# A change to a kernel

A Trainium2 kernel in raw Bass. Each change is traced through the code before it is run; then its result is given, and at the end why.

## The inputs

From the reference program:

~~~python
D_MODEL = 1024
BATCH = 1
SEQ = 256
DEPTH = 2
N_MEM = 256
HEAD_DIM = 64
MIX_WIDTH = D_MODEL
MEM_HEADS = 4
MEM_WIDTH = MEM_HEADS * HEAD_DIM
MAIN_WIDTH = MIX_WIDTH - MEM_WIDTH
SB_HEADS = MAIN_WIDTH // HEAD_DIM
CONV_WIDTH = 3
D_FF = -(-8 * D_MODEL // (3 * 256)) * 256
N_A_LAYERS = DEPTH // 2
N_B_LAYERS = DEPTH - N_A_LAYERS
BLOCK_Q = 128
EPS = 1e-6
CHUNK = 64
N_META = 16
Q_BLOCK = 128
N_MIXERS = 3
NEG_INF = -1e30
REL_BUCKETS = 32
REL_MAX_DIST = 128
REL_HEADS = 16
D_FF_2 = 2816
A_HEADS = 8
A_HD = 64
A_VD = 2 * A_HD
B_HEADS = 16
B_Q_RANK = 256
B_KV_RANK = 256
B_VD = 64
IDX_HEADS = 8
IDX_DIM = 64
TOPK_MAX = 256
C_Q_HEADS = 16
C_KV_HEADS = 2
C_GROUP = C_Q_HEADS // C_KV_HEADS
C_HD = 64
WINDOW = 128
WINDOW_CHUNKS = -(-WINDOW // CHUNK)
C_BEHIND = WINDOW_CHUNKS * CHUNK
_drawn_inputs = setup_inputs
def setup_inputs(seed=0):
    out = dict(first_inputs(seed))
    for name, value in second_inputs(seed + 1).items():
        if name != "x":
            out[name + "_2"] = value
    return out
def setup_inputs(seed=0):
    import zlib
    import numpy as np
    out = dict(_drawn_inputs(seed))
    spreads = {}
    factors = {'kv_norm': 2.742, 'mem_norm': 5.979, 'b_q_norm_2': 8.0}
    for name, (base, spread) in spreads.items():
        noise = np.random.default_rng([zlib.crc32(name.encode()), seed]).standard_normal(out[name].shape)
        drawn = base * np.exp(spread * noise) if base else spread * noise
        out[name] = __import__('jax').numpy.asarray(drawn.astype(out[name].dtype))
    for name, factor in factors.items():
        out[name] = (out[name] * factor).astype(out[name].dtype)
    return out
~~~

## The kernel

This version passes the check below. Parts that the changes do not touch are left out, as marked.

~~~python
from contextlib import ExitStack
import numpy as np
import concourse.bass as bass
from concourse import mybir
F32 = mybir.dt.float32
F32R = mybir.dt.float32r
ACT = mybir.ActivationFunctionType
ALU = mybir.AluOpType
AX = mybir.AxisListType
P = 128
D = 1024
KT = D // P
SEQ = 256
META = 16
TOK = META + SEQ
REAL = slice(META, TOK)
# ... lines 17 to 19 left out
HD = 64
# ... lines 21 to 28 left out
SLOT = 3 * KT * P
# ... lines 30 to 43 left out
G_CONV, G_LATENT, G_BQ = 104, 122, 126
# ... lines 45 to 47 left out
        self.name, self.count, self.dmas, self.size, self.first = name, count, dmas, size, None
# ... lines 49 to 73 left out
def two_blocks(nc, A, out):
    st, chunks = plan()
    ctx = ExitStack()
    def sb(name, shape, dt=F32, where=ctx):
        return where.enter_context(nc.sbuf_tensor(name, shape, dt))
    def sem(name):
        return ctx.enter_context(nc.semaphore(name))
    with ctx:
# ... lines 82 to 90 left out
        w_hi = [sb(f"w_hi{s}", [P, SLOT], F32R) for s in range(2)]
        w_lo = [sb(f"w_lo{s}", [P, SLOT], F32R) for s in range(2)]
        rstd, lnv, ssq, sq = sb("rstd", [P, TOK]), sb("lnv", [P, TOK]), sb("ssq", [P, TOK]), sb("sq", [P, 2, TOK])
        ident, ones, halves, tri = (sb(n, [P, P]) for n in ("ident", "ones", "halves", "tri"))
        eps, gains, small = sb("eps", [P, 1]), sb("gains", [P, P + KT]), sb("small", [P, 4])
# ... lines 96 to 98 left out
        with ExitStack() as one:
# ... lines 100 to 102 left out
            with ExitStack() as ph:
                act1_hi, act1_lo = sb("act1_hi", [P, FT, SEQ], F32R, ph), sb("act1_lo", [P, FT, SEQ], F32R, ph)
                gate1, up1 = sb("gate1", [P, 2, SEQ], F32, ph), sb("up1", [P, 2, SEQ], F32, ph)
            with ExitStack() as ph:
                xin, memin = sb("xin", [P, 2, D], F32, ph), sb("memin", [P, 2, D], F32, ph)
                metain = sb("metain", [META, D], F32, ph)
                vecs, vecs2 = sb("vecs", [P, P], F32, ph), sb("vecs2", [4, P], F32, ph)
            with ExitStack() as ph:
                qkv = sb("qkv", [P, 2, 3, SEQ], F32, ph)
                cu, cy = sb("cu", [P, 2, SEQ + 2], F32, ph), sb("cy", [P, 2, SEQ], F32, ph)
                vn, pm, ptm = sb("vn", [P, 2, P], F32, ph), sb("pm", [P, 4, MEM], F32, ph), sb("ptm", [P, 2, 2 * SEQ], F32, ph)
                nm1, sm1, rs1 = (sb(n, [P, 4], F32, ph) for n in ("nm1", "sm1", "rs1"))
                zm, sl = (sb(n, [P, 2, 384], F32, ph) for n in ("zm", "sl"))
                spl_hi, spl_lo = (sb(n, [P, 2, 384], F32R, ph) for n in ("spl_hi", "spl_lo"))
                tri_r, ones_r = (sb(n, [P, P], F32R, ph) for n in ("tri_r", "ones_r"))
                causal = sb("causal", [P, 384], F32, ph)
                row_sq = sb("row_sq", [P, 2, D], F32, ph)
                row_sums, row_sum = sb("row_sums", [P, 2, 2], F32, ph), sb("row_sum", [P, 2], F32, ph)
                diag = sb("diag", [P, 2, 2, P], F32, ph)
                rbT, brow = sb("rbT", [HEADS, 32], F32, ph), sb("brow", [HEADS, SPAN], F32, ph)
        bias = sb("bias", [P, HEADS, LOG])
        with ExitStack() as ph:
            act2_hi, act2_lo = sb("act2_hi", [P, FT, TOK], F32R, ph), sb("act2_lo", [P, FT, TOK], F32R, ph)
            gate2, up2 = sb("gate2", [P, 2, TOK], F32, ph), sb("up2", [P, 2, TOK], F32, ph)
        with ExitStack() as ph:
            aqkv = sb("aqkv", [P, 2, 3, TOK], F32, ph)
            asq, avn = sb("asq", [P, 2, TOK], F32, ph), sb("avn", [P, 3, P], F32, ph)
            al, apd = sb("al", [P, 2, LOG], F32, ph), sb("apd", [P, LOG], F32, ph)
            anm, asm, ars = (sb(n, [P, 3, 2], F32, ph) for n in ("anm", "asm", "ars"))
            apt, apt0 = sb("apt", [P, 384], F32, ph), sb("apt0", [P, TOK], F32, ph)
# ... lines 133 to 138 stand in the diff
            lq, rq = sb("lq", [P, 4], F32, ph), sb("rq", [P, 2, 4], F32, ph)
            bpt0 = sb("bpt0", [P, 2, SEQ], F32, ph)
            with ExitStack() as sub:
                ck, cks = (sb(n, [P, 2, TOK], F32, sub) for n in ("ck", "cks"))
                qi = sb("qi", [P, 4, SEQ], F32, sub)
# ... lines 144 to 147 left out
                ckn = sb("ckn", [P, 2, TOK], F32, sub)
# ... lines 149 to 158 left out
        bank = ctx.enter_context(nc.psum_tensor("bank", [P, 8, 512], F32))
# ... lines 160 to 172 left out
        weights_used, drained = sem("weights_used"), sem("drained")
# ... lines 174 to 186 left out
        y_full, y_hi_ready, y_ready = sem("y_full"), sem("y_hi_ready"), sem("y_ready")
# ... lines 188 to 192 left out
        s_tails, s_loga, s_probs = sem("s_tails"), sem("s_loga"), sem("s_probs")
        a_sq, a_sums, a_rms, a_qk, a_vt, a_v = (sem(n) for n in ("a_sq", "a_sums", "a_rms", "a_qk", "a_vt", "a_v"))
        a_logits, a_max, a_exp, a_pd, a_turned, a_pt = (sem(n) for n in ("a_logits", "a_max", "a_exp", "a_pd", "a_turned", "a_pt"))
        a_o, a_osq, a_osum, a_orms, a_oy = (sem(n) for n in ("a_o", "a_osq", "a_osum", "a_orms", "a_oy"))
# ... lines 197 to 202 stand in the diff
        b_sq, b_sums, b_rq, b_logits, b_max, b_exp = (sem(n) for n in ("b_sq", "b_sums", "b_rq", "b_logits", "b_max", "b_exp"))
        a_padded, b_padded = sem("a_padded"), sem("b_padded")
        b_p, b_turned, b_pt, b_o = (sem(n) for n in ("b_p", "b_turned", "b_pt", "b_o"))
        out_turned, out_a, out_v, stored = sem("out_turned"), sem("out_a"), sem("out_v"), sem("stored")
# ... lines 207 to 216 left out
        def width(c):
            return c.stop - c.start
# ... lines 219 to 222 left out
        def column(t, d):
            return t[:, d:d + 1] if isinstance(d, int) else t[:, bass.ds(d, 1)]
# ... lines 225 to 239 left out
        def stats_bank(e):
            if e == 0:
                return bank[:, 7, MEM:2 * MEM]
            return bank[:, {1: 3, 6: 6}.get(e, 7), 0:width(prep_cols[e])]
        def summed(e):
            return KT * (e - 2)
        class FeedForward:
            def __init__(self, n, cols, feeds, scale, hi, lo, gate, up, act_cols):
                self.n, self.cols, self.feeds, self.scale = n, cols, feeds, scale
                self.prep = feeds - 1
                self.hi, self.lo, self.gate, self.up, self.act_cols = hi, lo, gate, up, act_cols
# ... lines 251 to 262 left out
        INDEX_BANKS, VALUE_BANKS = (5, 6, 7, 3), (2, 4, 5, 6, 7, 2)
        out_banks = [(0, 1, 2, 3, 0, 1, 2, 3), (0, 1, 2, 4, 0, 1, 2, 4), (0, 1, 2, 6, 7, 1, 2, 6), (0, 1, 3, 4, 0, 1, 3, 4)]
        SHARED = ((3, 8), range(3, MT + 4))
        GATE, UP = slice(0, KT * P), slice(KT * P, 2 * KT * P)
# ... lines 267 to 274 stand in the diff
        def output_piece(n):
            return slice(D - LAST * P, D) if n else slice(0, D - LAST * P)
        def turned_output(n, t):
            if n:
# ... lines 279 to 286 left out
        def _(sp):
            def tiles(w, lo=0, hi=None):
                w = w if hi is None else w[:, lo:hi]
# ... lines 290 to 360 left out
            def load_bias(i):
                for col, q0, rows in ((COL_A, META, P), (COL_B, META + P, P), (COL_M, 0, META)):
                    windows = bass.AP(skewed.tensor, TOK - 1 - q0, [[HEADS * SPAN - 1, rows], [SPAN, HEADS], [1, width(col)]])
                    sp.dma_start(bias[0:rows, bass.ds(2 * i, 2), col], windows[:, bass.ds(2 * i, 2), :]).then_inc(bias_in, 16)
# ... lines 365 to 408 left out
        def _(gp):
# ... lines 410 to 468 left out
            def split_uv():
                gp.wait_ge(uv_hi_ready, 1)
                gp.tensor_tensor(uv_lo[:, :, :, :], uv[:, :, :, :], uv_hi[:, :, :, :].bitcast(F32), ALU.subtract).then_inc(uv_ready, 1)
# ... lines 472 to 484 left out
            gp.tensor_tensor(w_lo[1][:, n:2 * n], raw[1][:, n:2 * n], w_hi[1][:, n:2 * n].bitcast(F32),
                             ALU.subtract).then_inc(second_rest[1], 1)
# ... lines 487 to 496 left out
            def feed_forward(f):
                with gp.Fori(0, FT // 2) as i:
                    for s in range(2):
# ... lines 500 to 502 left out
                        gp.wait_ge(drained, f.ups.first + c + 1)
                        gp.tensor_tensor(up, gate, up, ALU.mult).then_inc(act_full, 1)
                        gp.wait_ge(act_hi_ready, f.acts + c + 1)
                        gp.tensor_tensor(tile(f.lo, c, f.act_cols), up, tile(f.hi, c, f.act_cols).bitcast(F32),
                                         ALU.subtract).then_inc(act_ready, 1)
# ... lines 508 to 559 left out
            gp.tensor_tensor(w_lo[g % 2][:, 0:n], raw[g % 2][:, 0:n], w_hi[g % 2][:, 0:n].bitcast(F32), ALU.subtract).then_inc(wo2_tile, 1)
# ... lines 561 to 568 left out
            def add_squares(c):
                gp.wait_ge(drained, st["uq"].first + c + 1)
                gp.tensor_tensor(qs[:, c % 2, 0:4:2, :], qs[:, c % 2, 0:4:2, :], qs[:, c % 2, 1:4:2, :], ALU.add).then_inc(b_sq, 1)
            gp.wait_ge(i_ckn_hi, 1)
            gp.tensor_tensor(ckn_lo[:, :, :], ckn[:, :, :], ckn_hi[:, :, :].bitcast(F32), ALU.subtract).then_inc(i_ckn_lo, 1)
            gp.wait_ge(rest_ready, st["uq"].first + 1)
            split(st["uq"].first + 1, 0, st["uq"].size).then_inc(rest_ready, 1)
            for c in range(2):
# ... lines 577 to 582 stand in the diff
                    ins = gp.tensor_tensor(bias[:, 2 * c:2 * c + 2, col], bias[:, 2 * c:2 * c + 2, col], across(score[:, col], 2), ALU.add)
                ins.then_inc(i_masked, 1)
                if c == 1:
                    split(st["uq"].first + 3, 0, st["uq"].size).then_inc(rest_ready, 1)
# ... lines 587 to 595 left out
        def _(act):
# ... lines 597 to 603 left out
            def split(stage, pair, s):
# ... lines 605 to 611 left out
                act.activation(w_hi[slot][:, 0:stage.size], raw[slot][:, 0:stage.size], ACT.Copy).then_inc(head_ready, 1)
            def split_gate_and_up(ups, pair, s, g, slot):
# ... lines 614 to 618 left out
                act.activation(w_hi[slot][:, GATE], raw[slot][:, GATE], ACT.Copy).then_inc(gate_head, 1)
                act.wait_ge(landed[slot], landed_at(ups, pair, s))
                act.wait_ge(weights_used, g - 1)
                act.activation(w_hi[slot][:, UP], raw[slot][:, UP], ACT.Copy).then_inc(head_ready, 1)
# ... lines 623 to 638 left out
            def inverse_rms(e):
                c = prep_cols[e]
                act.wait_ge(stats_done, e + 1)
                act.activation(lnv[:, c], stats_bank(e), ACT.Ln, bias=eps[:, 0:1], scale=1.0 / D).then_inc(ln_done, 1)
                act.wait_ge(ln_done, e + 1)
                act.activation(rstd_m[:, c] if e == 0 else rstd[:, c], lnv[:, c], ACT.Exp, scale=-0.5).then_inc(rstd_ready, 1)
            def y_head(n, d, c, src):
                act.activation(y_hi[:, d, c], src, ACT.Copy).then_inc(y_hi_ready, 1)
            def tile_ahead(stage):
# ... lines 648 to 650 left out
                act.activation(w_hi[g % 2][:, AHEAD], raw[g % 2][:, 0:KT * P], ACT.Copy).then_inc(tile_head, 1)
# ... lines 652 to 655 left out
            def first_tile_head(c, q, signal):
                t = slice(q * KT * P, (q + 1) * KT * P)
                act.wait_ge(first_in[c][q], 16)
                act.activation(w_hi[c][:, t], raw[c][:, t], ACT.Copy).then_inc(signal, 1)
# ... lines 660 to 688 left out
            def values_turned(n):
                act.wait_ge(v_turned, n + 1)
                act.activation(vn[:, :, :], bank[:, 6, 0:2 * P].rearrange("p (a b) -> p a b", b=P), ACT.Copy).then_inc(v_ready, 1)
            def mem_chain(u, split_next=None):
# ... lines 693 to 701 left out
                act.activation(ptm[:, :, :], bank[:, 6:8, :], ACT.Copy).then_inc(m_pt, 1)
            def split_first_tile(g):
                act.wait_ge(landed[g % 2], chunks.landed[g])
                act.wait_ge(weights_used, g - 1)
                act.activation(w_hi[g % 2][:, 0:KT * P], raw[g % 2][:, 0:KT * P], ACT.Copy).then_inc(stick_head, 1)
            def split_others(g):
                t = slice(KT * P, place(g)[0].size)
                act.activation(w_hi[g % 2][:, t], raw[g % 2][:, t], ACT.Copy).then_inc(head_ready, 1)
# ... lines 710 to 718 left out
            def pair_end(n, d):
                act.wait_ge(o_done, n + 1)
                act.activation(y_hi[:, d, REAL], bank[:, 3, 0:SEQ], ACT.Copy).then_inc(y_hi_ready, 1)
            def first_mixers(layer):
                m = st[f"mem{layer}"]
                for c in range(2 + MT):
# ... lines 725 to 739 left out
                    else:
                        act.wait_ge(y_full, c - 1)
                        act.activation(y_hi[:, c - 2, REAL], cy[:, c % 2, :], ACT.Copy).then_inc(y_hi_ready, 1)
                if not layer:
                    tile_ahead(st["wo0"])
            def diff_mixer():
                first = st["diff"].first
                def head_of_output(b):
                    act.wait_ge(a_oy, b + 1)
                    act.activation(y_hi[:, b, :], oy[:, :], ACT.Copy).then_inc(y_hi_ready, 1)
                def output_tile_head(q, signal):
# ... lines 751 to 753 left out
                    act.activation(w_hi[g % 2][:, t], raw[g % 2][:, t], ACT.Copy).then_inc(signal, 1)
                for i in range(10):
                    h, b = i - 1, i - 2
                    if 0 <= h < 8:
                        act.wait_ge(a_sums, h + 1)
                        settle(act.activation(qk_norms, qk_norms, ACT.Ln, bias=eps[:, 0:1], scale=1.0 / HD))
                        act.activation(qk_norms, qk_norms, ACT.Exp, scale=-0.5).then_inc(a_rms, 1)
# ... lines 761 to 764 left out
                    if b >= 0:
                        act.wait_ge(a_turned, b + 1)
                        act.activation(apt[:, :], bank[:, 3, 0:384], ACT.Copy)
                        act.activation(apt0[0:META, :], bank[0:META, 4, 0:TOK], ACT.Copy).then_inc(a_pt, 1)
# ... lines 769 to 774 left out
                    if 0 <= h < 8:
# ... lines 776 to 779 left out
                        act.activation(avn[:, 1:3, :], bank[:, 4, P:3 * P].rearrange("p (a b) -> p a b", b=P), ACT.Copy).then_inc(a_v, 1)
# ... lines 781 to 789 left out
                    if b >= 0:
                        act.wait_ge(a_osum, b + 1)
                        settle(act.activation(oln[:, :], bank[:, 3, 0:TOK], ACT.Ln, bias=eps[:, 0:1], scale=1.0 / P))
                        act.activation(oln[:, :], oln[:, :], ACT.Exp, scale=-0.5).then_inc(a_orms, 1)
# ... lines 794 to 798 left out
            def index():
                win, uqi = st["win"].first, st["uqi"].first
                act.wait_ge(drained, win + 1)
# ... lines 802 to 804 left out
                settle(act.activation(rcq[:, 0:SEQ], bank[:, 6, 0:SEQ], ACT.Ln, bias=eps[:, 0:1], scale=1.0 / 256))
                act.activation(rcq[:, 0:SEQ], rcq[:, 0:SEQ], ACT.Exp, scale=-0.5).then_inc(i_rcq, 1)
                act.wait_ge(i_cq, 1)
                act.activation(cq_hi[:, :, :], cq[:, :, :], ACT.Copy).then_inc(i_cq_hi, 1)
                act.wait_ge(drained, win + 2)
# ... lines 810 to 813 left out
                act.activation(rkd[:, :], bank[:, 7, 0:TOK], ACT.Ln, bias=eps[:, 0:1], scale=1.0 / HD)
                settle(act.activation(rck[:, :], bank[:, 5, 0:TOK], ACT.Ln, bias=eps[:, 0:1], scale=1.0 / 256))
                act.activation(rkd[:, :], rkd[:, :], ACT.Exp, scale=-0.5)
                act.activation(rck[:, :], rck[:, :], ACT.Exp, scale=-0.5).then_inc(i_rms, 1)
                split_ahead(uqi)
                act.wait_ge(i_ckn, 1)
                act.activation(ckn_hi[:, :, :], ckn[:, :, :], ACT.Copy).then_inc(i_ckn_hi, 1)
                for h in range(8):
                    if h == 2:
# ... lines 823 to 828 stand in the diff
                    act.activation(rel[:, h % 2, :], bank[:, INDEX_BANKS[h % 4], 0:LOGB], ACT.Relu, scale=HD ** -0.5).then_inc(i_rel, 1)
            def values(n):
                act.wait_ge(i_vb, n + 1)
                if n == 0:
                    act.wait_ge(b_padded, 1)
                k, half = width(KEY_TILES[n // 2]), n % 2
                act.activation(vb[0:k, n // 2, half * 512:(half + 1) * 512], bank[0:k, VALUE_BANKS[n], :], ACT.Copy).then_inc(i_vb_out, 1)
            def pick_mixer():
                index()
                first = st["uq"].first
                banks = bank[:, 0:2, :].rearrange("p a (b q) -> p (a b) q", q=SEQ)
                values(0)
# ... lines 841 to 847 stand in the diff
                    if i == 0:
                        for n in (1, 2):
                            values(n)
                    if i >= 4:
                        act.wait_ge(b_o, i - 3)
                        act.activation(y_hi[:, i - 4, REAL], bank[:, 2, HD:HD + SEQ], ACT.Copy).then_inc(y_hi_ready, 1)
                    if 1 <= i < 9:
                        act.wait_ge(b_sums, i)
                        settle(act.activation(lq[:, :], bank[:, 5, 384:388], ACT.Ln, bias=eps[:, 0:1], scale=1.0 / 256))
                        act.activation(rq[:, (i - 1) % 2, :], lq[:, :], ACT.Exp, scale=-0.5).then_inc(b_rq, 1)
# ... lines 858 to 862 left out
                    if 2 <= i < 10:
                        c = i - 2
                        act.wait_ge(b_max, c + 1)
                        for t, col in enumerate((COL_A, COL_B)):
                            for e in range(2):
                                p = bl[:, c % 3, e, col]
# ... lines 869 to 871 left out
                    if i >= 3:
                        act.wait_ge(b_turned, i - 2)
                        act.activation(bpt[:, :, :], bank[:, 5:7, 0:384], ACT.Copy)
                        act.activation(bpt0[0:META, :, :], bank[0:META, 7, :].rearrange("p (e q) -> p e q", e=2), ACT.Copy).then_inc(b_pt, 1)
# ... lines 876 to 879 left out
                act.activation(y_hi[:, 7, REAL], bank[:, 2, HD:HD + SEQ], ACT.Copy).then_inc(y_hi_ready, 1)
            def second_tile(stage):
                g, t = stage.first + 2, slice(KT * P, 2 * KT * P)
                act.wait_ge(weights_used, g - 1)
                act.activation(w_hi[g % 2][:, t], raw[g % 2][:, t], ACT.Copy).then_inc(head_ready, 1)
            def out_projection(n):
                stage, e, c, _ = outs[n]
                for i in range(4):
# ... lines 888 to 892 left out
                    act.wait_ge(drained, stage.first + i + 1)
# ... lines 894 to 899 left out
            def prepare_input(d, s):
# ... lines 901 to 903 left out
                act.activation(gated_sq[:, s, :], src, ACT.Square, scale=column(gains, G_FINAL + d)).then_inc(sq_ready, 1)
                act.activation(tile(xg_hi, d, REAL), src, ACT.Copy, scale=column(gains, G_REBASE + d)).then_inc(xg_hi_ready, 1)
            def input_rms():
                act.wait_ge(stats_done, 6)
                act.activation(lnv[:, REAL], stats_bank(5), ACT.Ln, bias=eps[:, 0:1], scale=1.0 / D).then_inc(ln_done, 1)
                act.wait_ge(ln_done, 6)
                act.activation(final_rstd[:, REAL], lnv[:, REAL], ACT.Exp, scale=-0.5).then_inc(rstd_ready, 1)
                act.wait_ge(input_ready, 1)
                act.activation(lnv[:, :], input_ssq, ACT.Ln, bias=eps[:, 0:1], scale=1.0 / D).then_inc(ln_done, 1)
                act.wait_ge(ln_done, 7)
                act.activation(rstd[:, :], lnv[:, :], ACT.Exp, scale=-0.5).then_inc(rstd_ready, 1)
            def feed_forward(f):
# ... lines 916 to 922 left out
                def split_halves():
# ... lines 924 to 926 left out
                    for q, signal in enumerate((half_head, head_ready)):
                        act.activation(w_hi[slot][:, q * n:(q + 1) * n], raw[slot][:, q * n:(q + 1) * n], ACT.Copy).then_inc(signal, 1)
                def up(c, s, split_next=None, split_last=None):
# ... lines 930 to 935 left out
                    act.activation(tile(f.hi, c, f.act_cols), f.up[:, s, f.act_cols], ACT.Copy).then_inc(act_hi_ready, 1)
# ... lines 937 to 946 left out
                if f.n == 4:
                    act.wait_ge(uv_in, 32)
                    act.activation(uv_hi[:, :, :, :], uv[:, :, :, :], ACT.Copy).then_inc(uv_hi_ready, 1)
# ... lines 950 to 955 left out
                def down(d, s):
                    if f.feeds < PREPS:
                        act.wait_ge(drained, downs.first + d + 1)
# ... lines 959 to 987 left out
            for n in range(2):
                act.wait_ge(out_turned, n + 1)
                act.activation(ot[:, 0, output_piece(n)], turned_output(n, 0), ACT.Copy).then_inc(out_a, 1)
        @block.vector
        def _(v):
# ... lines 993 to 997 left out
            def split(stage, pair, s):
# ... lines 999 to 1004 left out
                v.tensor_tensor(w_lo[slot][:, 0:n], raw[slot][:, 0:n], w_hi[slot][:, 0:n].bitcast(F32), ALU.subtract).then_inc(rest_ready, 1)
            def split_gate(ups, pair, s):
                slot = (ups.first + s) % 2
                v.wait_ge(gate_head, ups.acts + 2 * pair + s + 1)
                v.tensor_tensor(w_lo[slot][:, GATE], raw[slot][:, GATE], w_hi[slot][:, GATE].bitcast(F32), ALU.subtract).then_inc(gate_rest, 1)
            def split_up(ups, pair, s):
                slot = (ups.first + s) % 2
                v.wait_ge(head_ready, ups.first + 2 * pair + s + 1)
                v.tensor_tensor(w_lo[slot][:, UP], raw[slot][:, UP], w_hi[slot][:, UP].bitcast(F32), ALU.subtract).then_inc(rest_ready, 1)
# ... lines 1014 to 1024 left out
            def tile_ahead(n):
                slot = (outs[n][0].first + 2) % 2
                v.wait_ge(tile_head, (3, 4, 6, 7)[n])
                v.tensor_tensor(w_lo[slot][:, AHEAD], raw[slot][:, 0:KT * P], w_hi[slot][:, AHEAD].bitcast(F32),
                                ALU.subtract).then_inc(tile_rest, 1)
            def first_tile_of(g):
                t = slice(0, KT * P)
                v.wait_ge(head_ready, g + 1)
                v.tensor_tensor(w_lo[g % 2][:, t], raw[g % 2][:, t], w_hi[g % 2][:, t].bitcast(F32), ALU.subtract).then_inc(tile_rest, 1)
            v.wait_ge(vecs_turned, 1)
            v.tensor_copy(gains[:, 0:G_FIRST], bank[:, 7, 0:G_FIRST]).then_inc(gains_ready, 1)
            v.wait_ge(gains_ready, 1)
            first_tile = slice(0, KT * P)
            def split_first_tile(g):
                v.wait_ge(tile_head, g + 1)
                v.tensor_tensor(w_lo[g][:, first_tile], raw[g][:, first_tile], w_hi[g][:, first_tile].bitcast(F32),
                                ALU.subtract).then_inc(tile_rest, 1)
# ... lines 1042 to 1055 left out
            v.tensor_tensor(w_lo[0][:, second_tile_of], raw[0][:, second_tile_of], w_hi[0][:, second_tile_of].bitcast(F32),
                            ALU.subtract).then_inc(second_rest[0], 1)
# ... lines 1058 to 1063 left out
            v.tensor_tensor(w_lo[0][:, third_tile], raw[0][:, third_tile], w_hi[0][:, third_tile].bitcast(F32),
                            ALU.subtract).then_inc(rest_ready, 1)
# ... lines 1066 to 1088 left out
            def take(stage, u, p, to, src, factor, scale=None):
# ... lines 1090 to 1097 left out
                ins.then_inc(parts_read if p < 2 else drained, 1)
# ... lines 1099 to 1110 left out
            def stick_chain(u, take):
# ... lines 1112 to 1121 left out
                v.tensor_tensor(spl_lo[:, :, :], soft_tail, spl_hi[:, :, :].bitcast(F32), ALU.subtract).then_inc(s_soft_lo, 1)
                take(1)
                v.wait_ge(s_tails, u + 1)
                v.tensor_tensor(zm[:, :, :], zm[:, :, :], bank[:, 6:8, 0:384], ALU.subtract).then_inc(s_loga, 1)
                take(2)
            def pair_end(y_n, d):
                v.wait_ge(y_hi_ready, y_n + 1)
                v.tensor_tensor(y_lo[:, d, REAL], bank[:, 3, 0:SEQ], y_hi[:, d, REAL].bitcast(F32), ALU.subtract).then_inc(y_ready, 1)
# ... lines 1130 to 1138 left out
            def first_mixers(layer, e):
# ... lines 1140 to 1144 left out
                def take_part(u, p):
                    if u < 2:
                        factor, scale = (rstd_m[:, :], None) if p < 2 else (rstd[:, REAL], HD ** -0.5)
# ... lines 1148 to 1159 left out
                for c in range(2 + MT):
# ... lines 1161 to 1177 left out
                    else:
                        v.wait_ge(drained, m.first + c + 1)
# ... lines 1180 to 1184 left out
                        v.tensor_tensor(y_lo[:, c - 2, REAL], cy[:, c % 2, :], y_hi[:, c - 2, REAL].bitcast(F32), ALU.subtract).then_inc(y_ready, 1)
# ... lines 1186 to 1188 left out
            def diff_mixer():
# ... lines 1190 to 1199 left out
                def rest_of_output(b):
                    v.wait_ge(y_hi_ready, 2 * KT + b + 1)
                    v.tensor_tensor(y_lo[:, b, :], oy[:, :], y_hi[:, b, :].bitcast(F32), ALU.subtract).then_inc(y_ready, 1)
                for i in range(10):
# ... lines 1204 to 1212 left out
                    if 0 <= h < 8:
# ... lines 1214 to 1223 left out
                        if h == 7:
                            g, t = st["wo2"].first + 1, slice(KT * P, 2 * KT * P)
                            v.wait_ge(head_ready, g + 1)
                            v.tensor_tensor(w_lo[g % 2][:, t], raw[g % 2][:, t], w_hi[g % 2][:, t].bitcast(F32), ALU.subtract).then_inc(rest_ready, 1)
# ... lines 1228 to 1250 left out
            def index():
# ... lines 1252 to 1256 left out
                v.tensor_tensor(cq[:, :, :], bank[:, 3:5, 0:SEQ], across(rstd[:, REAL], 2), ALU.mult).then_inc(drained, 1)
# ... lines 1258 to 1264 left out
                v.tensor_tensor(cq_lo[:, :, :], cq[:, :, :], cq_hi[:, :, :].bitcast(F32), ALU.subtract).then_inc(i_cq_ready, 1)
# ... lines 1266 to 1269 left out
                v.tensor_tensor(ck[:, :, :], bank[:, 0:2, 0:TOK], across(rstd[:, :], 2), ALU.mult).then_inc(drained, 1)
                split_ahead(win + 1)
                v.wait_ge(weights_used, uqi + 1)
                v.tensor_copy(qi[:, :, :], bank[:, 3:5, :].rearrange("p a (b q) -> p (a b) q", q=SEQ)).then_inc(drained, 1)
# ... lines 1274 to 1301 left out
            def pick_mixer():
                index()
                first = st["uq"].first
                tiles = [(t, col, e) for t, col in enumerate((COL_A, COL_B)) for e in range(2)]
                def logits(c):
# ... lines 1307 to 1310 left out
                    for t, col, e in tiles:
                        ins = v.scalar_tensor_tensor(out=bl[:, c % 3, e, col], in0=bank[:, logit_bank(c) + e, col],
                                                     scalar=rq[:, c % 2, 2 * e + t:2 * e + t + 1], in1=bias[:, 2 * c + e, col], op0=ALU.mult, op1=ALU.add)
                    settle(ins)
                    for t, col in enumerate((COL_A, COL_B)):
                        ins = v.tensor_reduce(bnm[:, c % 2, t, :], bl[:, c % 3, :, col], AX.X, ALU.max, negate=True)
                    ins.then_inc(b_max, 1)
                def probs(c):
                    v.wait_ge(b_exp, c + 1)
                    settle(v.reciprocal(brs[:, c % 2, :, :], bsm[:, c % 2, :, :]))
# ... lines 1321 to 1327 stand in the diff
                        v.wait_ge(y_hi_ready, 3 * KT + i - 3)
                        v.tensor_tensor(y_lo[:, i - 4, REAL], bank[:, 2, HD:HD + SEQ], y_hi[:, i - 4, REAL].bitcast(F32),
                                        ALU.subtract).then_inc(y_ready, 1)
                    if i < 9:
# ... lines 1332 to 1340 left out
            def add_to_x(d, b, c, scale):
                return v.scalar_tensor_tensor(out=tile(x, d, c), in0=bank[:, b, 0:width(c)], scalar=scale, in1=tile(x, d, c),
                                              op0=ALU.mult, op1=ALU.add)
            def second_tile(n):
# ... lines 1345 to 1347 left out
                v.tensor_tensor(w_lo[g % 2][:, t], raw[g % 2][:, t], w_hi[g % 2][:, t].bitcast(F32), ALU.subtract).then_inc(rest_ready, 1)
            def out_projection(n):
                stage, e, c, _ = outs[n]
                for i in range(4):
                    v.wait_ge(weights_used, stage.first + i + 1)
                    add_to_x(2 * i, out_banks[n][2 * i], c, 1.0)
                    add_to_x(2 * i + 1, out_banks[n][2 * i + 1], c, 1.0).then_inc(drained, 1)
# ... lines 1355 to 1376 left out
            def feed_forward(f, before_last=None):
# ... lines 1378 to 1389 left out
                def split_halves():
                    slot, half = downs.first % 2, F // 2
                    for q, (there, count, signal) in enumerate(((half_head, f.n + 1, half_rest), (head_ready, downs.first + 1, rest_ready))):
                        t = slice(q * half, (q + 1) * half)
                        v.wait_ge(there, count)
                        v.tensor_tensor(w_lo[slot][:, t], raw[slot][:, t], w_hi[slot][:, t].bitcast(F32), ALU.subtract).then_inc(signal, 1)
                def up(c, s, first, split_next, gate_next=None):
# ... lines 1397 to 1402 left out
                    v.tensor_tensor(f.up[:, s, f.act_cols], bank[:, 2 * s + 1, 0:n], rstd[:, f.cols], ALU.mult).then_inc(drained, 1)
# ... lines 1404 to 1429 left out
                def down(d, s, next_weights=None):
                    v.wait_ge(weights_used, downs.first + d + 1)
                    add_to_x(d, 4 + s, f.cols, f.scale).then_inc(drained, 1)
# ... lines 1433 to 1465 left out
        def _(pe):
            mm = pe.matmul
            def product(to, slot, at, moving, cols, order=range(KT), before=None, start=True, stop=True):
                hi, lo = moving
# ... lines 1470 to 1477 left out
            def heads_first(to, slot, at, moving, cols, order, before, lows_ready, start=True, stop=True):
                hi, lo = moving
# ... lines 1480 to 1494 left out
            def stats(e):
# ... lines 1496 to 1498 left out
                mm(stats_bank(e), lhsT=ones[:, :], rhs=ssq[:, c], start=True, stop=True).then_inc(stats_done, 1)
            def input_stats():
                pe.wait_ge(ssq_ready, summed(7))
                pe.wait_ge(rstd_ready, 5)
                mm(stats_bank(5), lhsT=ones[:, :], rhs=ssq[:, REAL], start=True, stop=True).then_inc(stats_done, 1)
                mm(stats_bank(6)[:, 0:META], lhsT=ones[:, :], rhs=meta_ssq, start=True, stop=True)
                mm(stats_bank(6)[:, REAL], lhsT=ones[:, :], rhs=gated_ssq, start=True, stop=True).then_inc(stats_done, 1)
# ... lines 1506 to 1545 left out
            def turn_values(g, q):
                pe.wait_ge(drained, g + 1)
# ... lines 1548 to 1550 left out
            def mem_steps(u, g, q, mixer, y_n):
                def scores():
                    pe.wait_ge(drained, g + 1)
# ... lines 1554 to 1604 left out
            def mixer_part(stage, u, p, moving, cols, before=None, tiles=range(KT)):
                g, n = stage.first + u, mixer_order(stage, u)
                heads = g == 0 and p == 2 or g == 2 and p == 0
                if g == 0 and p == 0:
                    to, lows = bank[:, 0, 0:width(cols)], lambda: pe.wait_ge(tile_rest, first_tiles(stage, 0))
                    pe.wait_ge(tile_head, 1)
                    heads_first(to, 0, 0, moving, cols, range(KT // 2), before, lows, stop=False)
                    product(to, 0, 0, moving, cols, range(KT // 2, KT), before, start=False).then_inc(parts, 1)
# ... lines 1613 to 1623 left out
                if p == 2:
                    if g:
                        pe.wait_ge(drained, g)
# ... lines 1627 to 1679 left out
            def diff_steps(h):
# ... lines 1681 to 1688 left out
                def turn_values():
                    pe.wait_ge(drained, st["diff"].first + h + 1)
# ... lines 1691 to 1713 left out
                def outputs():
# ... lines 1715 to 1719 left out
                    mm(bank[:, 5, META + P:TOK], lhsT=avn[:, 2, :], rhs=apt[:, SEQ:384], start=False, stop=True).then_inc(a_o, 1)
                def out_sums():
                    pe.wait_ge(a_osq, h + 1)
                    mm(bank[:, 3, 0:TOK], lhsT=ones[:, :], rhs=osq[:, :], start=True, stop=True).then_inc(a_osum, 1)
# ... lines 1724 to 1759 left out
            def index():
                win, uqi = st["win"].first, st["uqi"].first
                pe.wait_ge(rest_ready, win + 1)
                for p in range(3):
                    if p == 1:
                        pe.wait_ge(drained, win)
# ... lines 1766 to 1793 left out
                pe.wait_ge(drained, uqi + 1)
# ... lines 1795 to 1805 left out
            def values(n):
# ... lines 1807 to 1814 left out
                for i, (r, c, u) in enumerate([(r, c, u) for r in range(2) for c, u in ((ckn_hi, uv_hi), (ckn_lo, uv_hi), (ckn_hi, uv_lo))]):
                    ins = mm(bank[0:width(keys), VALUE_BANKS[n], :], lhsT=c[:, r, keys], rhs=u[:, r, h, :].rearrange("p h n -> p (h n)"),
                             start=i == 0, stop=i == 5)
                ins.then_inc(i_vb, 1)
            def latent_product(g, b, tiles=range(4)):
                for t in tiles:
                    to = bank[:, b + t // 2, (t % 2) * SEQ:(t % 2 + 1) * SEQ]
                    for k in range(2):
                        w = slice(k * 512 + t * P, k * 512 + (t + 1) * P)
                        mm(to, lhsT=w_hi[g % 2][:, w], rhs=cq_hi[:, k, :], start=k == 0, stop=False)
                        mm(to, lhsT=w_hi[g % 2][:, w], rhs=cq_lo[:, k, :], start=False, stop=False)
                        ins = mm(to, lhsT=w_lo[g % 2][:, w], rhs=cq_hi[:, k, :], start=False, stop=k == 1)
                return ins
            def pick_queries(c):
                g = st["uq"].first + c
                pe.wait_ge(rest_ready, g + 1)
                if c:
# ... lines 1832 to 1837 stand in the diff
                    if c < 2:
                        pe.wait_ge(i_rel, 8)
                        pe.wait_ge(i_kk, 1)
                        pe.wait_ge(i_vb_out, 2 * c + 3)
# ... lines 1842 to 1852 stand in the diff
                                    if c:
                                        pe.wait_ge(b_rq, c)
                                    pe.wait_ge(b_sq, c + 1)
                                    n = 2 * t + r
                                    sums = mm(bank[:, 5, 384 + n:385 + n], lhsT=qs[:, c % 2, n // 2 * 2, n % 2 * P:(n % 2 + 1) * P], rhs=ones[:, 0:1],
# ... lines 1858 to 1873 left out
                def outputs():
# ... lines 1875 to 1877 left out
                    for k, (cols, p) in enumerate(probs):
                        for e in range(2):
                            v = slice((2 * c + e) * HD, (2 * c + e + 1) * HD)
                            ins = mm(bank[half(e), 2, cols], lhsT=vb[:, k, v], rhs=p[:, e, :], start=k == 0, stop=k == 2)
                    ins.then_inc(b_o, 1)
                return logits, turn_probs, outputs
            def pick_mixer():
                index()
                steps = [pick_steps(c) for c in range(8)]
                LOGITS, TURN, OUTPUTS = range(3)
                for n in range(2, 6):
                    values(n)
                for i in range(1, 11):
                    if i < 8:
                        pick_queries(i)
                    elif i == 8:
                        early(3, 0, range(4))
                    elif i == 9:
                        early(3, 1, range(4))
                        early(3, 0, range(4, 5))
                    else:
                        early(3, 1, range(4, 5))
                        early(3, 2, range(5))
# ... lines 1901 to 1914 left out
            def out_piece(n, i, q, order, before=None, **flags):
                stage, _, cols, _ = outs[n]
                at = AHEAD.start if (i, q) == (2, 0) else q * KT * P
                return product(bank[:, out_banks[n][2 * i + q], 0:width(cols)], (stage.first + i) % 2, at, (y_hi, y_lo), cols,
# ... lines 1919 to 1921 left out
            def early(n, p, places=range(EARLY)):
# ... lines 1923 to 1931 left out
                else:
                    pe.wait_ge(drained, outs[n][0].first)
# ... lines 1934 to 1938 left out
            def out_projection(n, *done):
                stage, _, _, order = outs[n]
                for i in range(4):
                    g = stage.first + i
                    for q in range(2):
                        if q == 1 or i != 2 or len(done) < 5:
                            pe.wait_ge(drained, max(g - 1, stage.first))
# ... lines 1946 to 1961 left out
            def feed_forward(f, before_last=None):
                ups, downs, n = f.ups, f.downs, width(f.cols)
                late = f.prep not in (6, 9)
                def up(c, s, before=None, between=None):
# ... lines 1966 to 1974 left out
                    pe.wait_ge(drained, ups.first + c - 1)
# ... lines 1976 to 2009 left out
                def down(d, s, before):
                    pe.wait_ge(drained, downs.first + d - 1)
                    product(bank[:, 4 + s, 0:n], (downs.first + s) % 2, 0, (f.hi, f.lo), f.act_cols, range(FT), before).then_inc(weights_used, 1)
# ... lines 2013 to 2020 left out
                pe.wait_ge(drained, downs.first)
# ... lines 2022 to 2046 left out
            def output(n):
                for i, d in enumerate(range(KT - LAST, KT) if n else range(KT - LAST)):
                    pe.wait_ge(drained, ffns[5].downs.first + d + 1)
# ... lines 2050 to 2067 left out
~~~

## The check

Each version is built for the chip and then run in the instruction-level simulator with its race detector on. The run must end, and the outputs must be finite and agree with the reference within bounds. A version can fail by a data race, a semaphore race, a deadlock, NaN or inf, wrong values, a read of memory that it has not written, or a refusal by the build. The simulator fills memory that was never written with NaN and refuses most reads of bytes that still belong to an earlier tile. The race detector takes semaphore waits and drains, with what follows from them, as order. Queue order serves between TensorE's matmuls and transposes, except in the row-tile case below; on another engine it does not order a compute instruction's write after an earlier compute instruction's read, whatever the distance. It also counts as data races, when nothing orders them, two engines on one PSUM bank and 32-partition quadrant, reads included; two matmuls from different row tiles of one tiling mode into one bank and quadrant; and two Pool instructions in which different Q7 cores both read or both write the same 16 partitions, the cores being counted from each operand's start partition. A wait on an engine's compute instruction covers its earlier compute instructions. Most reads of SBUF or PSUM bytes last written under another tensor's name are refused, padding included.

## Change 1, to the kernel above

~~~diff
--- before.py
+++ after.py
@@ -133,6 +133,7 @@
             osq, oln, oy = (sb(n, [P, TOK], F32, ph) for n in ("osq", "oln", "oy"))
         with ExitStack() as ph:
             kk = sb("kk", [P, 2, TOK], F32, ph)
+            kk_hi, kk_lo = sb("kk_hi", [P, 2, TOK], F32R, ph), sb("kk_lo", [P, 2, TOK], F32R, ph)
             cq_hi, cq_lo = sb("cq_hi", [P, 2, SEQ], F32R, ph), sb("cq_lo", [P, 2, SEQ], F32R, ph)
             kid, wi, top = sb("kid", [P, TOK], F32, ph), sb("wi", [P, 2, 8], F32, ph), sb("top", [P, 2, 8], F32, ph)
             rel, score, vb = sb("rel", [P, 2, LOGB], F32, ph), sb("score", [P, LOGB], F32, ph), sb("vb", [P, 3, D], F32, ph)
@@ -197,6 +198,7 @@
         i_cqs, i_cq_sum, i_rcq, i_cq, i_cq_hi, i_cq_ready = (sem(n) for n in ("i_cqs", "i_cq_sum", "i_rcq", "i_cq", "i_cq_hi", "i_cq_ready"))
         i_sq, i_sums, i_rms, i_ckn = (sem(n) for n in ("i_sq", "i_sums", "i_rms", "i_ckn"))
         i_ckn_hi, i_ckn_lo = sem("i_ckn_hi"), sem("i_ckn_lo")
+        i_kk_hi, i_kk_lo, b_q_lo = sem("i_kk_hi"), sem("i_kk_lo"), sem("b_q_lo")
         uv_hi_ready, uv_ready = sem("uv_hi_ready"), sem("uv_ready")
         i_kid, i_kk, i_wt, i_w, i_dot, i_rel, i_score = (sem(n) for n in ("i_kid", "i_kk", "i_wt", "i_w", "i_dot", "i_rel", "i_score"))
         i_vb, i_vb_out, i_mask, i_masked = sem("i_vb"), sem("i_vb_out"), sem("i_mask"), sem("i_masked")
@@ -267,8 +269,11 @@
         FEEDS = (0, 1, 3, 5)
         AHEAD = slice(2 * KT * P, 3 * KT * P)
         EARLY = 6
+        SPLIT_FROM = 2
         def queries(c):
             return raw[c % 2][:, 2 * KT * P:].rearrange("p (r q) -> p r q", q=SEQ)
+        def late_queries(c):
+            return [w[c % 2][:, 2 * KT * P:2 * KT * P + 4 * P].rearrange("p (r q) -> p r q", q=P) for w in (w_hi, w_lo)]
         def logit_bank(c):
             return 6 if c == 1 else 3
         LAST = 2
@@ -577,6 +582,8 @@
                 add_squares(c)
                 if c == 0:
                     split(st["uq"].first + 2, 0, st["uq"].size).then_inc(rest_ready, 1)
+            gp.wait_ge(i_kk_hi, 1)
+            gp.tensor_tensor(kk_lo[:, :, :], kk[:, :, :], kk_hi[:, :, :].bitcast(F32), ALU.subtract).then_inc(i_kk_lo, 1)
             gp.wait_ge(i_mask, 1)
             for c in range(1, 8):
                 for col in (COL_A, COL_B):
@@ -823,6 +830,9 @@
                         for r in range(2):
                             ins = act.activation(kk[:, r, :], ckn[:, r, :], ACT.Copy, scale=column(gains, G_BQ + r))
                         ins.then_inc(i_kk, 1)
+                        for r in range(2):
+                            ins = act.activation(kk_hi[:, r, :], ckn[:, r, :], ACT.Copy, scale=column(gains, G_BQ + r))
+                        ins.then_inc(i_kk_hi, 1)
                     act.wait_ge(i_dot, h + 1)
                     if h >= 2:
                         act.wait_ge(i_score, 2 * h - 2)
@@ -841,7 +851,11 @@
                 for i in range(11):
                     if i < 8:
                         act.wait_ge(weights_used, first + i + 1)
-                        act.activation(queries(i), banks, ACT.Copy)
+                        if i < SPLIT_FROM:
+                            act.activation(queries(i), banks, ACT.Copy)
+                        else:
+                            act.activation(queries(i)[:, :, 0:P], banks[:, :, 0:P], ACT.Copy)
+                            act.activation(late_queries(i)[0], banks[:, :, P:SEQ], ACT.Copy)
                         if i >= 2:
                             act.wait_ge(b_sums, i - 1)
                         act.activation(qs[:, i % 2, :, :], banks, ACT.Square).then_inc(drained, 1)
@@ -1321,7 +1335,14 @@
                     for t, col, e in tiles:
                         ins = v.tensor_scalar(bl[:, c % 3, e, col], bl[:, c % 3, e, col], brs[:, c % 2, t, e:e + 1], None, ALU.mult)
                     ins.then_inc(b_p, 1)
+                banks = bank[:, 0:2, :].rearrange("p a (b q) -> p (a b) q", q=SEQ)
+                def low_queries(c):
+                    hi, lo = late_queries(c)
+                    v.wait_ge(drained, first + c + 1)
+                    v.tensor_tensor(lo, banks[:, :, P:SEQ], hi.bitcast(F32), ALU.subtract).then_inc(b_q_lo, 1)
                 for i in range(1, 12):
+                    if SPLIT_FROM <= i < 8:
+                        low_queries(i)
                     if i == 11:
                         tile_ahead(3)
                     if i >= 4:
@@ -1832,6 +1853,8 @@
                     pe.wait_ge(drained, g)
                 else:
                     pe.wait_ge(drained, st["win"].first + 2)
+                if c > SPLIT_FROM:
+                    pe.wait_ge(b_q_lo, c - SPLIT_FROM)
                 latent_product(g, 0).then_inc(weights_used, 1)
             def pick_steps(c):
                 def logits():
@@ -1842,11 +1865,21 @@
                     else:
                         pe.wait_ge(b_max, c if c > 2 else 1)
                     pe.wait_ge(drained, st["uq"].first + c + 1)
+                    if c >= SPLIT_FROM:
+                        pe.wait_ge(i_kk_lo, 1)
+                        pe.wait_ge(b_q_lo, c - SPLIT_FROM + 1)
                     for e in range(2):
                         for t, col in enumerate((COL_A, COL_B)):
                             for r in range(2):
-                                ins = mm(bank[:, logit_bank(c) + e, col], lhsT=queries(c)[:, 2 * e + r, t * P:(t + 1) * P],
-                                         rhs=kk[:, r, 0:width(col)], start=r == 0, stop=r == 1)
+                                to = bank[:, logit_bank(c) + e, col]
+                                if t and c >= SPLIT_FROM:
+                                    hi, lo = (q[:, 2 * e + r, :] for q in late_queries(c))
+                                    mm(to, lhsT=hi, rhs=kk_hi[:, r, :], start=r == 0, stop=False)
+                                    mm(to, lhsT=hi, rhs=kk_lo[:, r, :], start=False, stop=False)
+                                    ins = mm(to, lhsT=lo, rhs=kk_hi[:, r, :], start=False, stop=r == 1)
+                                else:
+                                    ins = mm(to, lhsT=queries(c)[:, 2 * e + r, t * P:(t + 1) * P], rhs=kk[:, r, 0:width(col)],
+                                             start=r == 0, stop=r == 1)
                                 if e == 0:
                                     if c >= 3:
                                         pe.wait_ge(b_pt, c - 2)
~~~

### Trace

1. Hunks in order.
 - SBUF: adds `kk_hi`, `kk_lo`, each [P,2,272] F32R, 4352 bytes together per partition; later tensors of that phase move up.
 - Semaphores `i_kk_hi`, `i_kk_lo`, `b_q_lo`.
 - `SPLIT_FROM = 2`; `late_queries(c)` views columns 2048 to 2559 of `w_hi[c%2]` and `w_lo[c%2]`.
 - Pool: `kk_lo = kk - kk_hi`, before the `i_mask` wait.
 - ScalarE: writes `kk_hi` after `kk`.
 - ScalarE: for i >= 2 the first 128 query columns go to `raw`, the last 128 to `w_hi`.
 - VectorE: `low_queries(i)` for i = 2..7 reads banks 0 and 1 and writes `w_lo`.
 - TensorE: `pick_queries` waits on `b_q_lo` for c > 2.
 - TensorE: `logits` waits on `i_kk_lo` and `b_q_lo` for c >= 2; for t = 1 and c >= 2 it runs three F32R products instead of one fp32 product.

2. Legality. `kk_hi` and the query head are written by ScalarE `Copy` into F32R, the form that already writes `cq_hi`. `low_queries` has one PSUM input (`banks`) and one SBUF input (`hi`), within VectorE's one-PSUM-input rule. The Pool subtraction touches SBUF only, with all operands from partition 0. `kk_hi[:, r, :]` is 272 wide, and t = 1 previously used `kk[:, r, 0:width(col)]`. Does `COL_B` have width 272? `load_bias` gives it query start META+P and 128 rows, so the last query ends at key 272 = TOK, and `kk` holds only 272. The destination stays in its bank.

3. Accumulation. For t = 1, r = 0: `hi*kk_hi` starts, `hi*kk_lo` and `lo*kk_hi` add. For r = 1: three adds, the last with stop. The `sums` product between them goes to bank 5, while logits are in banks 3, 4 or 6, 7. The start for t = 1 clears has_written bits of the whole bank, but the t = 0 group there is finished, and the Trainium skill's PSUM page says data is not cleared. The dropped term lo*lo is small, so precision is not reduced materially.

4. Who writes the bytes first? The `kk_hi` products follow `pe.wait_ge(i_kk_lo, 1)`; Pool increments that after `gp.wait_ge(i_kk_hi, 1)`, which ScalarE raises after both r writes and after `kk`. The query head is written before `drained`, and `logits` waits `drained >= first+c+1`. The low part is covered by `b_q_lo >= c-1`: c = 2 waits 1, c = 7 waits 6. The remaining `raw` columns P:SEQ are read only when t = 1 and c < 2, where the full copy still runs. `qs` still takes all of `banks`.

5. Slot region. Latent weights use k*512 + t*P + 128, at most 1024, so columns 2048 and up are clear of them. Overwriting c-2's halves: ScalarE at i = 4 waits `weights_used >= first+5`, raised by `pick_queries(4)`; `logits(2)` ran in TensorE trip 3, earlier in queue. TensorE matmuls complete in program order, so that wait covers the old read. VectorE's `w_lo` write follows through `drained`. For c = 7, against c = 5, the same holds.

6. Does AHEAD collide? `tile_ahead` writes `w_hi[..][:, AHEAD]`, the same columns. VectorE's `tile_ahead(3)` stands at i == 11, after `logits(7)` of TensorE was consumed at i = 8. ScalarE's call for this stage is in left-out lines. A place after the exp of c = 7, which waits `b_max` 8, is ordered, since `b_max` 8 follows TensorE's last logits. The place itself is not printed.

7. Deadlock? VectorE trip 2 now first waits `drained >= first+3`. ScalarE i = 2 needs `weights_used` from `pick_queries(2)` and `b_sums` 1 from `logits(0)`; VectorE's own `logits(0)` was trip 1. TensorE trip 3 waits `b_q_lo` 1, given in VectorE trip 2. Middle: VectorE trip 5 needs ScalarE's `drained` 5, behind ScalarE trip 4, which waits `b_turned` 2 and `b_max` 3. `b_max` 3 comes from VectorE trip 3, and turn 1 needs probabilities 1, due by VectorE trip 4. Last: trip 7 needs `pick_queries(7)`, which waits `b_q_lo` 5 from trip 6. No new low query occurs at i >= 8. Pool's wait on `i_kk_hi` depends on ScalarE's index pass, which precedes ScalarE's pick loop. No cycle appears.

8. PSUM banks 0 and 1. `pick_queries(c)` waits `b_q_lo >= c-2`, which is `low_queries(c-1)` finished: c = 3 waits 1, c = 7 waits 5. For c = 2 there is no earlier low read. ScalarE's own reads precede VectorE's by `drained`.

9. After c = 7, `early(3, 0, range(4))` at TensorE trip 8 writes `out_banks[3][0]` = bank 0. Is `low_queries(7)` finished? The printed `drained` wait covers only ScalarE's part, and the wait for `b_q_lo` 6 stands in `logits(7)`, whose place in the trip is not printed. A race on bank 0 is possible here.

10. What else orders it? VectorE trip 7 runs `low_queries(7)` first and only then `y_lo[:, 3, REAL]` from bank 2, raising `y_ready`. `outputs` of c = 4 rewrites bank 2, so it must follow that read; its waits are left out, but a sound version of it must stand behind `y_ready` of pair 3. Which trip holds it? `logits(c)` with c >= 3 waits `b_pt` c-2 before reusing bank 5, so turning lags as step i-3 in trip i. If outputs go in the same trip as that turn, `outputs(4)` is in trip 7, before `early` in trip 8, and its wait covers `low_queries(7)`. That also fits `early` taking exactly places 0 to 3 at i = 8. If outputs lag one more trip, the race stands. Lines 1901 to 1914 decide and are left out.

11. Bank 1 is written by `early(3, 1, ...)` at i = 9. By then trip 8 must have run `logits(7)`, since only c = 7 remains and `b_max` 8 is needed for the last turn; that carries `b_q_lo` 6. Closed.

12. Moved tensors. `cq_hi` and what follows shift by 4352 bytes over the previous phases' bytes. All printed users write before reading, under their own names. Growth is small and the total cannot be formed from the printed lines.

13. Weighing. Operands, counts, slot reuse and precision hold. The riskiest access is VectorE's read of bank 0 in `low_queries(7)` against `early(3, 0, ...)`; the closing order is `y_lo[:, 3, REAL]` issued after it in VectorE trip 7, awaited by the bank 2 rewrite. A data race there is the leading alternative, with the space total next. The forecast is a pass, with moderate confidence.

Verdict before the run: it passes the check (chance of passing: 63 in 100).

### Result

The version failed with a data race.

~~~text
PsumBankConflict: PSUM bank conflict (core 0): PE WRITE(bank) and the earlier DVE READ(bank) both use PSUM bank 0, partitions 0-31, and nothing orders them: the earlier instruction is DVE instruction #1166 and engine PE is only synchronized with DVE instructions through #1165.
Prior Instruction I-5641 : DVE TensorTensor wait:S[drained]>=197 out=[dt.float32r@w_lo1_set+2048:[[3072, 128], [1, 512]]] in=[dt.float32@bank_set+128:[[4096, 128], [256, 4], [1, 128]], dt.float32@w_hi1_set+2048:[[3072, 128], [1, 512]]] op=AluOpType.subtract  update:S[b_q_lo]++1
Current Instruction I-13248 :  PE Matmult wait:S[y_ready]>=25 out=[dt.float32@bank_set:[[4096, 128], [1, 256]]] in=[dt.float32r@y_hi_set+16:[[2176, 128], [1, 256]], dt.float32r@w_hi1_set:[[3072, 128], [1, 128]]] start_tensor_calc=True stop_tensor_calc=False tile_size=(128, 128) tile_position=(0, 0) 
~~~

## Trying a fix

Step 9 found it. DVE #1166, raising `b_q_lo` after `drained` 197, is `low_queries(7)`; PE's matmul behind `y_ready` 25 is `early(3, 0, range(4))`, place 0. Bank 0 needs `b_q_lo` 6 before that call, which also covers bank 1; `pick_queries(7)` waited only for 5.

~~~diff
--- before.py
+++ after.py
@@ -1925,4 +1925,5 @@
                         pick_queries(i)
                     elif i == 8:
+                        pe.wait_ge(b_q_lo, 8 - SPLIT_FROM)
                         early(3, 0, range(4))
                     elif i == 9:
~~~

The wait orders all six low reads before the output product in bank 0 and, by queue, before bank 1. It continues the pattern of `pick_queries(c)`, which waits for the low queries of c-1 at the head of trip c, and `low_queries(7)` appears to need nothing from TensorE trip 8, so a deadlock is unlikely. The main remaining risk is ScalarE's unprinted place for writing `AHEAD`, over the head that `logits(7)` reads. A pass is more likely than not. Chance of passing: 77 in 100.

The patched version passed the check.

The run confirms that the added wait leaves no race, deadlock or wrong value in the simulator; the patched version was not run on a chip. It cures the fault and keeps the whole change. The feared clash over `AHEAD` did not show, though ScalarE's place for it stays unprinted. The printed lines show no other place to mend.

## Why change 1 failed

A PSUM bank and 32-partition quadrant may be rewritten only after every other engine's last read of it. ScalarE raises `drained` to 197 before the new VectorE read can start, so a wait for that count does not cover the read. Before the change only ScalarE read these query banks, and likely `pe.wait_ge(drained, outs[n][0].first)` protected them. A chip is exposed too: by the Trainium skill's PSUM page, an overlap raises `PSUM_COLLISION` and returns wrong data.

The trace in hindsight. Step 9 named the right pair; step 10 weakened it. It supposed that `outputs(4)` ran in TensorE trip 7 behind `y_ready` of pair 3, so that "its wait covers `low_queries(7)`". The message contradicts that supposition, since TensorE was not ordered even behind `low_queries(7)`, which precedes `y_lo[:, 3, REAL]`.

"That also fits `early` taking exactly places 0 to 3" was no support either. The first place needs only the first pair's output, which VectorE signals in trip 4.

The change itself shows the need: for c > 2, `pick_queries(c)` waits for the low queries of c - 1, a wait that would be idle if `logits(c - 1)` always came first. The same pattern at i == 8 asks for the sixth increment. Step 13 ranked the possible race below a pass on the same inferred order, and what it calls "the closing order" does not hold.

To carry over. When a change adds another engine's read of PSUM banks that a loop reuses each trip, give the same completion wait to whatever takes those banks after the last trip, unless another wait already orders it behind the new read. A wait for the older reader's signal does not cover a new reader that starts after that signal.
